# A change to a kernel

A Trainium2 kernel in Tile. Each change is traced through the code before it is run; then its result is given, and at the end why.

## The inputs

From the reference program:

~~~python
D_MODEL = 1024
BATCH = 1
SEQ = 512
DEPTH = 1
DSA_PATTERNS = ((128, 1), (512, 4), (2048, 16))
DSA_GROUPS = 3
DSA_HEADS = 8
DSA_HEAD_DIM = 64
DSA_WIDTH = DSA_HEADS * DSA_HEAD_DIM
DSA_BLOCK = 128
ROPE_THETA = 10000.0
GDN_HEADS = 8
GDN_KEY_DIM = 64
GDN_VAL_DIM = 64
GDN_K_WIDTH = GDN_HEADS * GDN_KEY_DIM
GDN_V_WIDTH = GDN_HEADS * GDN_VAL_DIM
GDN_CONV = 4
GDN_CHUNK = 64
NORM_EPS = 1e-6
IN_SIZES = (
    DSA_GROUPS * 3 * DSA_WIDTH,
    DSA_WIDTH,
    2 * GDN_K_WIDTH + GDN_V_WIDTH,
    GDN_V_WIDTH,
    GDN_HEADS,
    GDN_HEADS,
    D_MODEL,
    D_MODEL,
)
IN_WIDTH = sum(IN_SIZES)
GRID_W = 64
CTX_LEN = 256
HEAD_DIM = D_MODEL // 16
A_HEADS = 4
B_HEADS = 4
C_HEADS = 8
A_WIDTH = A_HEADS * HEAD_DIM
B_WIDTH = B_HEADS * HEAD_DIM
C_WIDTH = C_HEADS * HEAD_DIM
MIX_WIDTH = A_WIDTH + B_WIDTH + C_WIDTH
HGRN_CHUNK = 16
HGRN_F_FLOOR = 1e-20
RWKV_W_RANK = 64
RWKV_A_RANK = 64
RWKV_G_RANK = 128
RWKV_LN_EPS = 64e-5
NA_WIN_ROWS = 8
NA_WIN_COLS = 16
def setup_inputs(seed=0):
    out = dict(first_inputs(seed))
    for name, value in second_inputs(seed + 1).items():
        if name != "x":
            out[name + "_2"] = value
    return out
def setup_inputs(seed=0):
    import zlib
    import numpy as np
    out = dict(_drawn_inputs(seed))
    spreads = {}
    factors = {'gdn_norm_w': 3.034,
     'ctx_2': 13.748,
     'norm1_gain_2': 8.0,
     'norm2_gain_2': 37.808,
     'b_ada_2': 2.973,
     'hgrn_gn_gain_2': 64.0,
     'rwkv_w_up_2': 30.384,
     'rwkv_a0_2': 8.0,
     'rwkv_kk_scale_2': 200.0,
     'rwkv_k_a_2': 8.0,
     'rwkv_ln_gain_2': 200.0,
     'rwkv_ln_bias_2': 200.0,
     'na_q_gain_2': 64.0,
     'na_k_gain_2': 64.0,
     'na_rpb_2': 200.0,
     'b_router_group_2': 64.0,
     'b_router_expert_2': 64.0,
     'c_ctx_2': 6.438,
     'rwkv_w0_2': 8.0}
    for name, (base, spread) in spreads.items():
        noise = np.random.default_rng([zlib.crc32(name.encode()), seed]).standard_normal(out[name].shape)
        drawn = base * np.exp(spread * noise) if base else spread * noise
        out[name] = jnp.asarray(drawn.astype(out[name].dtype))
    for name, factor in factors.items():
        out[name] = (out[name] * factor).astype(out[name].dtype)
    return out
~~~

## The kernel

This version passes the check below. Parts that the changes do not touch are left out, as marked.

~~~python
from contextlib import ExitStack
import numpy as np
import concourse.bacc as _bacc
import concourse.bass as bass
import concourse.tile as tile
from concourse import mybir
from concourse.bass_utils import run_bass_kernel_spmd
F32 = mybir.dt.float32
F32R = mybir.dt.float32r
I32 = mybir.dt.int32
AF = mybir.ActivationFunctionType
OP = mybir.AluOpType
AX = mybir.AxisListType
PSUM = bass.MemoryType.PSUM
P = 128
T = 512
D = 1024
KD = 8
TC = 256
NEG = -1e30
class Pack:
    def __init__(self):
        self.at, self.parts, self.n = {}, [], 0
# ... lines 24 to 28 left out
        self.at[name] = (self.n, a.shape[1])
# ... lines 30 to 32 left out
        return np.ascontiguousarray(np.concatenate(self.parts, 1).astype(np.float32, copy=False))
def rows(v):
    return np.ascontiguousarray(np.asarray(v).reshape(-1, P).T)
def chunk_t(W):
    K, N = W.shape
    return np.ascontiguousarray(W.reshape(K // P, P, N // P, P).transpose(2, 1, 0, 3).reshape(N // P, P, K))
def chunk_r(W):
    K, N = W.shape
# ... lines 41 to 217 left out
class Kern:
# ... lines 219 to 221 left out
    def name(self, s):
        self.n += 1
        return f"{s}_{self.n}"
# ... lines 225 to 230 left out
    def split(self, raw, n, hi=None, lo=None, pool=None, tag="w", lo_engine=None):
        nc = self.nc
        if hi is None:
            hi = pool.tile([P, n], F32R, tag=tag + "hi", name=self.name("hi"))
        if lo is None:
            lo = pool.tile([P, n], F32R, tag=tag + "lo", name=self.name("lo"))
# ... lines 237 to 241 left out
        raw = self.wp.tile([P, n], F32, tag="wraw", name=self.name("wraw"), bufs=self.wraw_bufs)
        getattr(self, "wq", nc.sync).dma_start(raw, src)
        return self.split(raw, n, pool=self.wp, tag="w", lo_engine=lo_engine)
# ... lines 245 to 247 left out
        nc.tensor.matmul(ps, lh, rh, start=start, stop=False, **kw)
        nc.tensor.matmul(ps, lh, rl, start=False, stop=False, **kw)
        nc.tensor.matmul(ps, ll, rh, start=False, stop=stop, **kw)
    def gemm_t(self, src, h, kd=KD, m=P, ncol=T):
        hi, lo = self.weights(src, kd * m)
        ps = self.gp.tile([P, T], F32, tag="g", name=self.name("g"))
# ... lines 254 to 257 left out
    def block1_norm(self):
# ... lines 259 to 271 left out
        ps = self.gp.tile([P, T], F32, tag="g", name=self.name("g"))
# ... lines 273 to 278 left out
        nc.tensor.matmul(ps, ones, s, start=True, stop=True)
        self.rsqrt(rstd, ps, 1e-6)
        hi = self.pp.tile([P, KD, T], F32R, name="h1hi", tag="res")
        lo = self.p1.tile([P, KD, T], F32R, name="h1lo")
# ... lines 283 to 291 left out
        nc.scalar.activation(out, out, AF.Exp, scale=-0.5)
# ... lines 293 to 306 left out
    def gdn(self):
        nc, gw = self.nc, self.gw
        I = self.I
# ... lines 310 to 314 left out
        ps = self.gp.tile([P, T], F32, tag="g", name=self.name("g"))
# ... lines 316 to 324 left out
        nc.scalar.activation(e, e, AF.Exp, scale=-1.0)
# ... lines 326 to 424 left out
        B = self.dy.tile([P, 1, 32, 32], F32, tag="g4", name="gB", bufs=2)
# ... lines 426 to 438 left out
        S = None
        for c in range(8):
# ... lines 441 to 479 left out
            if c < 7:
                S = Sn
# ... lines 482 to 563 left out
    def dsa(self):
# ... lines 565 to 570 left out
        for g in range(3):
            vt = [self.dx.tile([P, T], F32, tag="dv", name=self.name("dv"), bufs=5) for _ in range(4)]
            for hf in range(2):
                pv = [self.gp.tile([P, 2, 256], F32, tag="g", name=self.name("g")) for _ in range(2)]
                for kk in range(2):
                    wh, wl = self.weights(I["w_v"][4 * g + 2 * hf + kk])
                    for i in range(4):
                        for k in range(4 * kk, 4 * kk + 4):
                            cs = slice((k % 4) * 256, (k % 4) * 256 + 256)
                            hh, hl = (self.perm(x[:, k, :], g, i) for x in self.h1)
# ... lines 581 to 587 left out
            for p in range(4):
# ... lines 589 to 603 left out
                for b in range(2):
                    h, r = 2 * p + b, slice(64 * b, 64 * b + 64)
                    hv = slice(64 * h, 64 * h + 64)
                    for i0 in range(0, 4, 2 if g == 0 else 4):
# ... lines 608 to 610 left out
                        for i in range(i0, i0 + (2 if g == 0 else 4)):
                            if g == 0:
                                lo = 0 if i else P
# ... lines 614 to 657 left out
        M = dw.tile([8, T], F32, tag="draw", name="dM", bufs=2)
# ... lines 659 to 672 left out
        for g in range(3):
            hi, lo = (self.dx.tile([8, T], F32R, tag=n, name=self.name("dwt"), bufs=b) for n, b in (("dv", 5), ("dp", 3)))
# ... lines 675 to 688 left out
    def block1_tail(self):
        nc, gw, dw, I = self.nc, self.gw, self.dw, self.I
        parts = []
        for src, o, hl in ((I["w_gz"], self.ob, "AT"), (I["w_z"], self.oa, "do")):
            if hl == "do":
                hi, lo = ([self.dy.tile([P, T], F32R, tag="do", name=self.name("ma"), bufs=12) for _ in range(4)] for _ in range(2))
            else:
                t = [self.dy.tile([P, 2, T], F32R, tag="AT", name=self.name("mb"), bufs=4) for _ in range(4)]
                hi, lo = ([t[2 * a + p // 2][:, p % 2, :] for p in range(4)] for a in range(2))
# ... lines 698 to 745 left out
        for ps, s in ((p2, sums[1]), (p1, sums[0])):
# ... lines 747 to 751 left out
        nc.scalar.activation(r2, r2, AF.Exp, scale=-0.5)
# ... lines 753 to 756 left out
        ps = self.gp.tile([P, T], F32, tag="g", name=self.name("g"))[:, :TC]
# ... lines 758 to 765 left out
    def c(self, name, rows=P):
        o, n = self.cat[name]
        return self.cst[:rows, o:o + n]
    def v(self, name, rows=P):
# ... lines 770 to 789 left out
    def block2_in(self):
# ... lines 791 to 799 left out
        hi, lo = (p2.tile([P, KD, TC], F32R, name=n) for n in ("hchi", "hclo"))
        A = self.tw.tile([P, KD], F32, name="modAc")
# ... lines 802 to 804 left out
        hi, lo = (p2.tile([P, KD, T], F32R, name=n) for n in ("hlhi", "hllo"))
        A = self.tw.tile([P, KD], F32, name="modAl")
# ... lines 807 to 809 left out
        self.hl = (hi, lo)
        nc.sync.dma_start(self.r1d, self.r1)
        V = nc.vector
# ... lines 813 to 816 left out
        ps = self.gp.tile([P, T], F32, tag="g", name=self.name("g"))[:3 * KD, :P]
        nc.tensor.transpose(ps, self.mod2, self.c("ident"))
        row = self.tw.tile([3 * KD, P], F32, name="mod2r")
        nc.scalar.activation(row, ps, AF.Copy)
        self.mod2d = self.dp.tile([3, D], F32, name="mod2d")
# ... lines 822 to 829 left out
    def gemm2(self, src, lat=True, ctx=True):
        hi, lo = self.weights(src)
# ... lines 832 to 842 left out
    def rwkv_in(self):
# ... lines 844 to 850 left out
        def mix(ch, out, ctx=True):
            for ps, n, o in zip(self.gemm2(I["w_rw"][ch], ctx=ctx), (TC, T), (0, TC if ctx else 0)):
                if ps is None:
                    continue
                raw, nb = self.rtmp(n + 2), self.rtmp(n)
# ... lines 856 to 880 left out
        self.nc.scalar.activation(out, x, AF.Tanh, scale=0.5)
# ... lines 882 to 884 left out
    def rwkv(self):
# ... lines 886 to 905 left out
        nc.scalar.activation(kk, kk, AF.Ln, scale=float(2 ** 20))
        nc.scalar.activation(kk, kk, AF.Exp, scale=-0.5, bias=self.eps(10 * float(np.log(2))))
# ... lines 908 to 915 left out
        def front(j):
# ... lines 917 to 934 left out
            es, si = tmp(T), tmp(T)
# ... lines 936 to 981 left out
            B = rw.tile([P, 32, 32], F32, tag="rB", name=self.name("rB"), bufs=2)
# ... lines 983 to 1075 left out
        ready = front(0)
        for i in range(6):
            now = ready
            first = self.tc.cur_priority
            if i < 5:
                ready = front(i + 1)
# ... lines 1082 to 1106 left out
    def tokens_of(self, src, n, h, tiles):
        banks = [self.gp.tile([P, 2, 256], F32, tag="g", name=self.name("g")) for _ in range((len(tiles) + 1) // 2)]
        for kk in range(2):
            wh, wl = self.weights(src[kk])
            for i, (hh, hl) in enumerate(tiles):
                for k in range(4 * kk, 4 * kk + 4):
                    cs = slice((k % 4) * 256, (k % 4) * 256 + 256)
                    last = i % 2 == 1 or i == len(tiles) - 1
                    self.mm3(banks[i // 2][:, i % 2, :], (hh(k), hl(k)), (wh[:, cs], wl[:, cs]),
# ... lines 1116 to 1119 left out
    def project(self):
        nc, I = self.nc, self.I
        N = 768
# ... lines 1123 to 1130 left out
        tiles = self.token_tiles(self.hc, 2) + self.token_tiles(self.hl, 4)
# ... lines 1132 to 1136 left out
        def rows(dst, i, o):
            nc.sync.dma_start(dst[256 * i:256 * i + 256].rearrange("(a p) d -> p a d", p=P), o)
        def window_rows(hf, i, o):
            if i == 0:
                return rows(self.nvd[:, 256 * hf:256 * hf + 256], 0, o)
            for a in range(2):
                for q in range(2):
                    nc.sync.dma_start(self.nvw[2 * hf + q, 2 * a:2 * a + 2, :, i - 1, :].rearrange("r c d -> (r c) d"),
                                      o[:, a, P * q:P * q + P])
        def columns(src, dst, ctx=None, func=AF.Copy):
            pc, pl = self.gemm2(src, ctx=ctx is not None)
            o = st(T if ctx is None else N)
            if ctx is not None:
# ... lines 1150 to 1169 left out
        for hf in range(2):
            tokens(I["w_nv"][2 * hf:2 * hf + 2], lambda i, o: window_rows(hf, i, o))
        tokens(I["w_hi"], lambda i, o: rows(self.hvd, i, o))
        l = self.v("lb")
        lb, nb = (self.gs.tile([P, 4], F32, name=n) for n in ("hlb", "hnb"))
        nc.vector.tensor_sub(lb, l, l)
        nc.scalar.activation(lb, lb, AF.Exp)
        nc.vector.reciprocal(nb, lb)
        nc.vector.tensor_mul(lb, lb, nb)
        nc.vector.tensor_sub(lb, lb, lb)
        nc.vector.tensor_scalar(nb, lb, -1.0, 1.0, OP.mult, OP.add)
        for p in range(2):
            columns(I["w_hg"][p], self.hqd[p])
        for p in range(2):
            for d in range(2):
# ... lines 1185 to 1187 left out
                for o, sign in ((f, 1.0), (k, -1.0)):
                    for x, t in zip((o[:, :TC], o[:, TC:]), ps):
                        nc.scalar.activation(x, t, AF.Sigmoid, scale=sign)
                nc.vector.tensor_scalar(f, f, nb[:, c:c + 1], lb[:, c:c + 1], OP.mult, OP.add)
                nc.vector.tensor_scalar(k, k, nb[:, c:c + 1], None, OP.mult)
# ... lines 1193 to 1196 left out
    def hgrn(self):
# ... lines 1198 to 1203 left out
        pairs = [([], [], hw.tile([P, T], F32, tag="hq", name=self.name("hq"), bufs=2),
                  hw.tile([P, T], F32, tag="hg", name=self.name("hg"), bufs=2)) for _ in range(2)]
        for p, (lf, kx, q, sgt) in enumerate(pairs):
            for d in range(2):
                lf.append(hw.tile([P, N], F32, tag="hlf", name=self.name("hlf"), bufs=4))
                nc.sync.dma_start(lf[d], self.hfd[p, d])
            nc.sync.dma_start(q, self.hqd[p])
            for d in range(2):
                kx.append(hw.tile([P, N], F32, tag="hk", name=self.name("hk"), bufs=4))
# ... lines 1213 to 1220 left out
        for lf, *_ in pairs:
            for x in lf:
                nc.vector.tensor_scalar(x, x, 1e-20, None, OP.max)
                nc.scalar.activation(x, x, AF.Ln, scale=8.0)
                nc.vector.tensor_scalar(x, x, float(np.log(8.0)), None, OP.subtract)
        outs = []
        for p, (lf, kx, q, sgt) in enumerate(pairs):
            L = slice(TC, N)
            kt = [hw.tile([P, 6, P], F32, tag="hkt", name=self.name("hkt"), bufs=4) for _ in range(2)]
# ... lines 1230 to 1253 left out
            EF, EB = (hw.tile([P, T], F32, tag="hE", name=self.name("hE"), bufs=4) for _ in range(2))
            PT = [hw.tile([P, 4, P], F32, tag="hPT", name=self.name("hPT"), bufs=4) for _ in range(2)]
            def scores(Q, K, level):
                ps = [psum().rearrange("p (j x) -> p j x", j=4) for _ in range(2)]
# ... lines 1258 to 1262 left out
                for b in range(2):
                    if level is None:
# ... lines 1265 to 1312 left out
            S = hw.tile([P, 2, 4, 64], F32, tag="hS", name=self.name("hS"), bufs=2)
            for d in range(2):
# ... lines 1315 to 1322 left out
                for i, c in enumerate(order[1:5], 1):
                    dst = S[:, d, order[i + 1] - 2, :]
# ... lines 1325 to 1327 left out
            for b in range(2):
                r = slice(64 * b, 64 * b + 64)
                for j in range(4):
# ... lines 1331 to 1333 left out
                    for d, x in enumerate((PF, SB)):
                        nc.tensor.matmul(pi[r, cs], S[r, d, j, :], x[r, cs], start=d == 0, stop=d == 1)
            o, sq = (hw.tile([P, T], F32, tag="ho", name=self.name("ho"), bufs=4) for _ in range(2))
# ... lines 1337 to 1339 left out
            outs.append((o, sq))
        pn = []
        for o, sq in outs:
            pn.append(psum())
# ... lines 1344 to 1346 left out
        for p, (o, sq) in enumerate(outs):
            nc.scalar.activation(sq, sq, AF.Exp, scale=-0.5)
# ... lines 1349 to 1351 left out
    def na(self):
# ... lines 1353 to 1368 left out
        def prepare(p):
# ... lines 1370 to 1373 left out
            for a in range(2):
# ... lines 1375 to 1383 left out
                if a:
# ... lines 1385 to 1387 left out
                    out.append(k)
                else:
                    q = nw.tile([P, 4, 8, 16], F32, tag="nq", name=self.name("nq"), bufs=2)
                    o, g = q, gr
                    out.append(q.rearrange("p j r c -> p j (r c)"))
# ... lines 1393 to 1399 left out
            bias = nw.tile([P, 2, 3, 256], F32, tag="nb", name=self.name("nb"), bufs=2)
# ... lines 1401 to 1404 left out
        after, self.tc.cur_priority = self.tc.cur_priority, self.soon
        ready = prepare(0)
# ... lines 1407 to 1409 left out
        def scores(p, j, b):
            nonlocal ready
            if j + b == 0:
                work[p] = (*ready, nw.tile([P, 4, 2, 3], F32, tag="nst", name=self.name("nst"), bufs=2))
                if p < 3:
                    ready = prepare(p + 1)
# ... lines 1416 to 1422 left out
            nc.vector.tensor_tensor_reduce(out=pr[:, :256], in0=ps[:, :256], in1=bias[:, b, (0, 1, 1, 2)[j], :],
                                           scale=1.0, scalar=NEG, op0=OP.add, op1=OP.max, accum_out=s(0))
# ... lines 1425 to 1439 left out
        def values(p, j, b, pT):
# ... lines 1441 to 1456 left out
            hi, lo = (gr(u[:, 4 + p, :]) for u in self.mixed)
            pt = pt.rearrange("p (j r c) -> p j r c", j=4, c=16)
            nc.scalar.activation(hi, pt, AF.Copy)
            nc.vector.tensor_sub(lo, pt, hi.bitcast(F32))
# ... lines 1461 to 1470 left out
    def out_start(self):
        nc, I, tl, op = self.nc, self.I, self.tl, self.op
        x = self.x = tl.tile([P, KD, T], F32, name="x1b")
        r1 = op.tile([P, T], F32, name="r1b")
        nc.sync.dma_start(r1, self.r1d)
        self.rsqrt(r1, r1, 1e-6)
        for k in range(KD):
            nc.sync.dma_start(x[:, k, :], self.x1d[k])
            nc.vector.scalar_tensor_tensor(x[:, k, :], x[:, k, :], self.v("final_w")[:, k:k + 1], r1, OP.mult, OP.mult)
        self.g2 = self.pc3.tile([P, D], F32, name="g2row")
        nc.sync.dma_start(self.g2, self.mod2d[2].partition_broadcast(P))
        self.mod8 = self.pc3.tile([P, 2, KD], F32, name="mod8")
        nc.sync.dma_start(self.mod8, self.mod2d[0:2].rearrange("a (p k) -> p a k", k=KD))
        wr = op.tile([P, KD, 36], F32, name="wr")
        nc.sync.dma_start(wr, I["w_r"])
        wide = lambda a, n: self.mod2[:, 8 * a:8 * a + 8, None].to_broadcast([P, KD, n])
        self.wrA = tl.tile([P, KD, 36], F32, name="wrA")
        nc.gpsimd.tensor_mul(self.wrA, wr, wide(0, 36))
        bs = op.tile([P, KD, P], F32, name="spread")
        nc.gpsimd.tensor_mul(bs, self.c("ones")[:, None, :].to_broadcast([P, KD, P]), wide(1, P))
        ps = self.gp.tile([P, T], F32, tag="g", name=self.name("g"))[:, :36]
        for k in range(KD):
            nc.tensor.matmul(ps, bs[:, k, :], wr[:, k, :], start=k == 0, stop=k == KD - 1)
        self.bw = tl.tile([P, 36], F32, name="bw")
        nc.vector.tensor_add(self.bw, ps, self.v("b_r"))
    def out_projection(self, a, b):
# ... lines 1497 to 1504 left out
        if n < 4:
            wc = []
            for k in range(a, b):
                raw = op.tile([P, KD, P], F32, tag="woraw", name=self.name("wo"), bufs=2)
                nc.sync.dma_start(raw, I["w_o2"][:, :, k * P:(k + 1) * P].rearrange("m p c -> p m c"))
                wc.append(self.split(raw, 0, *(op.tile([P, KD, P], F32R, tag="wo" + u, name=self.name("wo" + u), bufs=2)
                                               for u in "hl")))
# ... lines 1512 to 1519 left out
    def tail(self):
        nc, tc, tl, x = self.nc, self.tc, self.tt, self.x
        V = nc.vector
        self.h2 = [[self.hp.tile([P, D], F32R, name=self.name("h2")) for _ in range(2)] for _ in range(4)]
        row = lambda i, hf: x[:, 4 * hf:4 * hf + 4, i * P:(i + 1) * P]
        pl = self.tnp.tile([P, 4, 128], F32, tag="tn", name="tlg")
# ... lines 1526 to 1535 stand in the diff
                q, o = tl.tile([P, 4, P], F32, tag="nq", name=self.name("nq"), bufs=2), sums[:, hf, i:i + 1]
                if hf and i < 3:
                    nc.scalar.activation(q, ps[i], AF.Square, scale=D ** -0.5, accum_out=o)
                    rest.append((row(i, hf), ps[i]))
                    continue
                if hf:
                    V.tensor_copy(row(i, hf), ps[i])
                else:
                    nc.scalar.activation(row(i, hf), ps[i], AF.Copy)
                V.tensor_tensor_reduce(out=q, in0=row(i, hf), in1=row(i, hf), scale=1.0 / D, scalar=0.0, op0=OP.mult,
                                       op1=OP.add, accum_out=o)
        def put(hf):
# ... lines 1548 to 1560 stand in the diff
        for _ in range(3):
            V.tensor_mul(t, r, r)
            V.scalar_tensor_tensor(t, s, -0.5, t, OP.mult, OP.mult)
            V.scalar_tensor_tensor(r, t, 1.5, r, OP.add, OP.mult)
        lg = tl.tile([P, 4, 36], F32, name="lg")
        V.tensor_mul(lg, pl[:, :, :36], r[:, :, None].to_broadcast([P, 4, 36]))
        V.tensor_add(lg, lg, self.bw[:, None, :].to_broadcast([P, 4, 36]))
        last, slots = self.route(lg)
        for o, ps in rest:
# ... lines 1570 to 1579 stand in the diff
        W = self.c("rt_iota")
        iota = lambda n, o=0: W[:, o:o + n]
        def t(*s, dt=F32):
            return tl.tile([P, *s], dt, name=self.name("ro"))
        def pick(p, n):
# ... lines 1585 to 1610 left out
        V.scalar_tensor_tensor(p2, o1, -2.0, pe, OP.mult, OP.add)
        o2, m2 = pick(p2, 8)
        M = t(2, 4, 32)
        for j, o in enumerate((o1, o2)):
# ... lines 1615 to 1621 stand in the diff
        V = nc.vector
        W = self.c("rt_iota")
        iota = lambda n, o=0: W[:, o:o + n]
        pr = self.tlp.tile([P, T], F32, tag="tp", name="trk", bufs=5)[:, :160].rearrange("p (a e) -> p a e", e=32)
        flat = lambda ap: ap.rearrange("p a e -> p (a e)")
        kw = dict(stop=False, skip_group_check=True)
        nc.tensor.matmul(flat(pr[:, 0:4]), self.c("rt_tri"), flat(A), start=True, **kw)
        for n in (4, 3, 2, 1):
            nc.tensor.matmul(flat(pr[:, 5 - n:5]), self.c("ones"), flat(A[:, 0:n]), start=False, stop=n == 1, skip_group_check=True)
        both = lambda ap: ap[:, None].to_broadcast([P, 2, 4, 32])
        def picked(src):
            tt, dst = tl.tile([P, 2, 4, 32], F32, tag="pick", name=self.name("pick"), bufs=1), t(8)
            V.tensor_mul(tt, M, both(src))
            V.tensor_reduce(dst, tt.rearrange("p j t e -> p (j t) e"), AX.X, OP.add)
            return dst
        ej = picked(iota(32)[:, None, :].to_broadcast([P, 4, 32]))
        rk = picked(pr[:, 0:4])
# ... lines 1639 to 1641 left out
        V.scalar_tensor_tensor(key, ej, 64.0, key, OP.mult, OP.add)
        return lambda: self.tables(lg, mg, m1, m2, M, both, picked, softmax_den, t, pr, ej, rk)
    def tables(self, lg, mg, m1, m2, M, both, picked, softmax_den, t, pr, ej, rk):
        nc, tl, pp = self.nc, self.tt, self.pc3
        V = nc.vector
        W = self.c("rt_iota")
        iota = lambda n, o=0: W[:, o:o + n]
        _, gw, _ = softmax_den(lg[:, :, 0:4], mg, 4)
# ... lines 1650 to 1665 left out
        oj = picked(off[:, None, :].to_broadcast([P, 4, 32]))
# ... lines 1667 to 1671 left out
        V.scalar_tensor_tensor(oj, oj, 31.0, ej, OP.add, OP.subtract)
        V.tensor_scalar(f, f, 0.0, None, OP.is_gt)
        V.tensor_mul(oj, oj, f)
        V.tensor_add(ej, ej, oj)
        C, rh = t(8, 48), t(8, 2, 48)
        V.tensor_tensor(C, iota(48)[:, None, :].to_broadcast([P, 8, 48]), ej[:, :, None].to_broadcast([P, 8, 48]), OP.is_equal)
# ... lines 1678 to 1680 left out
        pt = self.tlp.tile([P, T], F32, tag="tp", name="ttab", bufs=5)[:, :96]
        for j in range(2):
            c = slice(4 * j, 4 * j + 4)
            S = tl.tile([P, 4, 2, 64], F32, tag="slot", name=self.name("slot"), bufs=1)
            V.tensor_tensor(S, iota(64)[:, None, None, :].to_broadcast([P, 4, 2, 64]),
                            rk[:, c, None, None].to_broadcast([P, 4, 2, 64]), OP.is_equal)
            for i in range(4 * j, 4 * j + 4):
                nc.tensor.matmul(pt, S[:, i - 4 * j].rearrange("p b s -> p (b s)"), rh[:, i].rearrange("p a c -> p (a c)"),
# ... lines 1689 to 1699 left out
        c16, eo = tl.tile([P, 16, 32], F32, tag="slot", name="c16", bufs=1), t(16)
# ... lines 1701 to 1709 left out
        ov = tl.tile([64, 16, 2], I32, name="ovs")
# ... lines 1711 to 1713 left out
        ow = tl.tile([P, 16], F32, name="ows")
# ... lines 1715 to 1718 left out
    def after_split(self):
        es = ExitStack()
        if self.ready:
            es.enter_context(self.tc.issue_after(self.split_hi.ins))
            es.enter_context(self.tc.issue_after(self.split_lo.ins))
        return es
    def picked(self, q):
        nc = self.nc
        at = self.hp.tile([P, 8], F32, tag="at", name=self.name("at"), bufs=2)
        nc.vector.tensor_scalar(at, self.key, -128.0 * q, None, OP.add)
        S, S1 = (self.hp.tile([P, 4, P], F32R, tag=n, name=self.name(n), bufs=b) for n, b in (("S", 2), ("S1", 1)))
# ... lines 1730 to 1736 stand in the diff
        tr = lambda: self.trp.tile([P, 4, P], F32, tag="tr", name=self.name("tr"), bufs=2)
        g = self.hp.tile([P, D], F32, tag="xg", name=self.name("xg"), bufs=1)
        for h in range(2):
            c = slice(512 * h, 512 * h + 512)
            ps = tr().rearrange("p k t -> p (k t)")
            for i in range(4):
                for a in range(2):
                    nc.tensor.matmul(ps[:n], S[:, i, :n], self.h2[i][a][:, c], start=i + a == 0, stop=i + a == 4)
            with self.after_split():
                nc.scalar.activation(g[:n, c], ps[:n], AF.Copy)
            yield
        fs = []
        for h in range(2):
            ps = tr()
            for k in range(4):
                nc.tensor.transpose(ps[:, k, :n], g[:n, 4 * h + k::8], self.c("ident")[:n, :n])
            f = self.hp.tile([P, 4, P], F32, tag="xf", name=self.name("xf"), bufs=2)
            A, B = (self.mod8[:, a, 4 * h:4 * h + 4, None].to_broadcast([P, 4, n]) for a in range(2))
            with self.after_split():
                nc.vector.tensor_mul(f[:, :, :n], ps[:, :, :n], A)
            add.tensor_add(f[:, :, :n], f[:, :, :n], B)
            fs.append(f.rearrange("p k (b s) -> p k b s", s=64)[:, :, :nb])
            yield
        for h, f in enumerate(fs):
            o = xw[:, 4 * h:4 * h + 4]
            with self.after_split():
                nc.scalar.activation(o[:, :, :nb, 0, :], f, AF.Copy)
                nc.vector.tensor_sub(o[:, :, :nb, 1, :], f, o[:, :, :nb, 0, :].bitcast(F32))
            yield
    def rows_at(self, idx):
        nc = self.nc
        S = self.hp.tile([P, 4, P], F32R, tag="S", name=self.name("S"), bufs=2)
        at = self.hp.tile([P, 8], F32, tag="at", name=self.name("at"), bufs=2)[:64]
        nc.vector.tensor_copy(at[:, 4:5], idx)
        eq = self.hp.tile([P, D], F32, tag="xg", name=self.name("xe"), bufs=1)[:64, :T].rearrange("s (i t) -> s i t", t=P)
        ps = self.trp.tile([P, 4, 2, 64], F32, tag="tr", name=self.name("tr"), bufs=2)
# ... lines 1773 to 1775 left out
            nc.tensor.transpose(ps[:, i, 0], eq[:, i], self.c("ident")[:64, :64])
        nc.scalar.activation(S[:, :, :64], ps[:, :, 0], AF.Copy)
        return S
    def load(self, src):
        raw = self.er.tile([P, 2048], F32, tag="er", name=self.name("er"), bufs=self.er_bufs)
        self.nc.sync.dma_start(raw, src)
        return raw
    def start(self, srcs):
        self.srcs, self.raws, self.ready, self.side = srcs, [], [], iter(())
        while len(self.raws) < min(self.er_bufs, len(srcs)):
            self.raws.append(self.load(srcs[len(self.raws)]))
    def ahead_to(self, i):
        while len(self.ready) < min(i, len(self.srcs)):
            j = len(self.ready)
            if j == len(self.raws):
                self.raws.append(self.load(self.srcs[j]))
            self.ready.append(self.piece(self.raws[j]))
    def stream(self):
        for i in range(len(self.srcs)):
            self.ahead_to(i + self.ahead + 1)
            next(self.side, None)
            yield self.ready[i]
    def piece(self, raw):
        nc, n = self.nc, 512 * self.parts
        hi, lo = (self.hl.tile([P, n], F32R, tag="m" + u, name=self.name("e" + u), bufs=self.hl_bufs) for u in ("hi", "lo"))
        self.split_hi = nc.scalar.activation(hi, raw[:, :n], AF.Copy)
        self.split_lo = nc.vector.tensor_sub(lo, raw[:, :n], hi.bitcast(F32))
        return [[u[:, 512 * i:512 * i + 512] for u in ((hi, lo) if i < self.parts else (raw,))] for i in range(4)]
    def times(self, ps, x, part, start, stop):
        for w in part:
            self.nc.tensor.matmul(ps, x if w.dtype == F32R else x.bitcast(F32), w, start=start and w is part[0],
                                  stop=stop and w is part[-1])
    def joined(self, ps, scale=None):
        nc, mo = self.nc, self.mo
        a = mo.tile([64, T], F32, tag="mj", name=self.name("ej"), bufs=3)
        with self.after_split():
            nc.scalar.activation(a, ps[64:128], AF.Copy, **({} if scale is None else {"scale": scale[64:128]}))
        o = mo.tile([64, T], F32, tag="ms", name=self.name("es"), bufs=5)
        if scale is None:
            nc.vector.tensor_add(o, ps[0:64], a)
        else:
            nc.vector.scalar_tensor_tensor(o, ps[0:64], scale[0:64], a, OP.mult, OP.add)
        return o
    def expert_in(self, pieces, xs):
        nc = self.nc
        gu = []
        for a in range(2):
            ps = self.mop.tile([P, T], F32, tag="gu", name=self.name("gu"), bufs=4)
            for h in range(2):
                for k, part in enumerate(next(pieces)):
                    self.times(ps, xs(4 * h + k), part, h + k == 0, h == 1 and k == 3)
            gu.append(self.joined(ps))
            if a == 0:
                nc.scalar.activation(gu[0], gu[0], AF.Silu)
        nc.gpsimd.tensor_mul(gu[0], gu[0], gu[1])
        return gu[0]
    def expert_out(self, pieces, hid, w, idx):
        nc, mo = self.nc, self.mo
        pt = self.trp.tile([P, 4, 2, 64], F32, tag="tr", name=self.name("tr"), bufs=2)
        for k in range(4):
            nc.tensor.transpose(pt[:, k, 0, :], hid[:, k::4], self.c("ident")[:64, :64])
        hs = mo.tile([P, 4, 2, 64], F32R, tag="mh", name=self.name("eh2"), bufs=2)
        nc.scalar.activation(hs[:, :, 0, :], pt[:, :, 0, :], AF.Copy)
        nc.vector.tensor_sub(hs[:, :, 1, :], pt[:, :, 0, :], hs[:, :, 0, :].bitcast(F32))
        py = [self.mop.tile([P, T], F32, tag="y", name=self.name("py"), bufs=2) for _ in range(2)]
        for h in range(2):
            for i, part in enumerate(next(pieces)):
                k = 2 * h + i // 2
                self.times(py[i % 2], hs[:, k].rearrange("p a s -> p (a s)"), part, k == 0, k == 3)
        y = mo.tile([64, D], F32, tag="my", name=self.name("ey"), bufs=2)
        for n in range(2):
            o = self.joined(py[n], w)
            nc.gpsimd.tensor_mul(y[:, n * T:n * T + T], o, self.g2[:64, n * T:n * T + T])
        nc.gpsimd.indirect_dma_start(out=self.O["out_0"], out_offset=bass.IndirectOffsetOnAxis(ap=idx, axis=0), in_=y,
                                     in_offset=None, bounds_check=T - 1, oob_is_err=False, compute_op=OP.add)
    def weight_piece(self, e):
        I = self.I
        def src(i):
            w = I[("w_eg", "w_eu", "w_ed")[i // 2]]
            w = w[e] if isinstance(e, int) else w[bass.ds(e, 1)].rearrange("a p n -> (a p) n")
            return w[:, (i % 2) * 2048:(i % 2) * 2048 + 2048]
        return src
    def all_pieces(self):
        srcs = []
        for e in range(33):
            srcs += [self.weight_piece(e)(i) for i in range(4 if e < 32 else 0)]
            srcs += [self.weight_piece(e - 1)(i) for i in range(4, 6 if e else 4)]
        return srcs
    def experts(self):
        mo = self.mo
# ... lines 1866 to 1872 stand in the diff
            pass
        pieces = self.stream()
        last = None
        for e in range(33):
            hid = None
            if e < 32:
                q, b = e // 2, e % 2
                if b == 0 and q < 15:
                    self.side = take(q + 1)
                hid = self.expert_in(pieces, lambda k: xw[q][:, k, b].rearrange("p a s -> p (a s)"))
            if e:
                self.expert_out(pieces, last, self.wt[:, e - 1:e], self.si[:64, e - 1:e])
            last = hid
    def more_experts(self):
        nc, tc, mo = self.nc, self.tc, self.mo
        n = nc.values_load(self.eoi[0:1, 16:17], min_val=0, max_val=16)
        with tc.For_i(0, n, 1) as i:
            et = mo.tile([1, 1], I32, tag="oe", name="oe", bufs=1)
            nc.sync.dma_start(et, self.eod[:, bass.ds(i, 1)])
            e = nc.values_load(et[0:1, 0:1], engines=[mybir.EngineType.SP], min_val=0, max_val=31)
            ix = mo.tile([64, 2], I32, tag="oi", name="oi", bufs=1)
            nc.sync.dma_start(ix, self.ovi[bass.ds(i, 1)].rearrange("a s b -> (a s) b"))
            w = mo.tile([P, 1], F32, tag="ow", name="ow", bufs=1)
            nc.sync.dma_start(w, self.ovw[bass.ds(i, 1)].rearrange("a s -> (a s)")[:, None])
            xw = mo.tile([P, KD, 1, 2, 64], F32R, tag="xw", name="oxw", bufs=1)
            self.ready = []
            for _ in self.rows_of(xw, self.rows_at(ix[:, 0:1]), 64, nc.vector):
                pass
            self.start([self.weight_piece(e)(i) for i in range(6)])
            pieces = self.stream()
            hid = self.expert_in(pieces, lambda k: xw[:, k, 0].rearrange("p a s -> p (a s)"))
            self.expert_out(pieces, hid, w, ix[:, 1:2])
    def run(self):
# ... lines 1906 to 1908 left out
        def pool(es, name, bufs=1, **kw):
            p = es.enter_context(tc.tile_pool(name=name, bufs=bufs, **kw))
            setattr(self, name, p)
        nc = self.nc
        with ExitStack() as es:
            pool(es, "kp")
            pool(es, "dp", space=bass.MemoryType.DRAM)
            self.mix = self.dp.tile([KD, P, T], F32, name="mix")
            pool(es, "pc")
            ew = es.enter_context(ExitStack())
            pool(ew, "wp", 2)
            right = es.enter_context(ExitStack())
            pool(right, "pp", side="right")
# ... lines 1922 to 1932 left out
            with ExitStack() as e2:
# ... lines 1934 to 1940 left out
                right = es.enter_context(ExitStack())
                pool(right, "rw", side="right")
                for n, b in (("rmp", 2), ("rcp", 2)):
                    pool(right, n, b, space=PSUM, side="right")
# ... lines 1945 to 1949 left out
            pool(es, "pc3")
            self.cst, self.cat = self.pc3.tile([P, C3.n], F32, name="c3"), C3.at
            nc.gpsimd.dma_start(self.cst, self.I["c3"])
            self.wq = nc.sync
            left = es.enter_context(ExitStack())
# ... lines 1955 to 1957 left out
            with ExitStack() as e2:
                pool(e2, "hw", side="right")
                pool(e2, "hmp", 4, space=PSUM, side="right")
                self.hgrn()
            with ExitStack() as e2:
                e3 = e2.enter_context(ExitStack())
                pool(e3, "tl", side="right")
                e4 = e3.enter_context(ExitStack())
                pool(e4, "op", side="right")
                pool(e4, "wp", 2, side="right")
                pool(e4, "gp", 3, space=PSUM, side="right")
                self.mixed = tuple(self.op.tile([P, KD, T], F32R, name=n) for n in ("mxh", "mxl"))
                self.na()
                self.out_start()
                for a, b in ((0, 4), (4, 6), (6, 7), (7, 8)):
                    self.out_projection(a, b)
                left.close()
                self.er_bufs, self.hl_bufs, self.ahead, self.parts = 8, 3, 2, 3
                pool(e2, "er")
                self.start(self.all_pieces())
                e4.close()
                pool(e2, "hl")
                pool(e2, "hp")
                pool(e2, "trp", space=PSUM)
                self.ahead_to(2)
                with ExitStack() as e4:
                    pool(e4, "tnp", space=PSUM)
                    pool(e4, "tlp", space=PSUM)
                    pool(e4, "tt", side="right")
                    self.tail()
                e3.close()
                with ExitStack() as e3:
                    pool(e3, "mo")
# ... lines 1991 to 1993 left out
def kernel(**inputs):
# ... lines 1995 to 1997 left out
    I = {k: nc.dram_tensor(f"in_{k}_dram", v.shape, mybir.dt.from_np(v.dtype), kind="ExternalInput").ap()
         for k, v in arrays.items()}
    O = {"out_0": nc.dram_tensor("out_0_dram", (T, D), F32, kind="ExternalOutput").ap()}
# ... lines 2001 to 2003 left out
    return r.results[0]["out_0_dram"].reshape(1, T, D).astype(np.float32, copy=False)
~~~

## The check

Each version is built for the chip and then run in the instruction-level simulator with its race detector on. The run must end, and the outputs must be finite and agree with the reference within bounds. A version can fail by a data race, a semaphore race, a deadlock, NaN or inf, wrong values, a read of memory that it has not written, or a refusal by the build. The simulator fills memory that was never written with NaN and refuses most reads of bytes that still belong to an earlier tile. Tile gives a tile its slot at its first write; tiles of one tag take their slots in the order in which the code first writes them, while other ready work may be reordered; a deadlock over slots is found when the kernel is built.

## Change 1, to the kernel above

~~~diff
--- before.py
+++ after.py
@@ -1526,10 +1526,12 @@
         sums = tl.tile([P, 2, 4], F32, name="nsq")
         rest = []
         for hf in range(2):
-            ps = [self.tlp.tile([P, 4, P], F32, tag="tp", name=self.name("tp"), bufs=5) for _ in range(4)]
+            ps = [(self.tlp if hf or i > 1 else self.trp).tile([P, 4, P], F32, tag="tp" if hf or i > 1 else "tr",
+                                                               name=self.name("tp"), bufs=5 if hf or i > 1 else 2) for i in range(4)]
             for m in range(4 * hf, 4 * hf + 4):
                 for i in range(4):
                     nc.tensor.transpose(ps[i][:, m % 4], x[:, m, i * P:(i + 1) * P], self.c("ident"))
+                for i in range(4):
                     nc.tensor.matmul(pl[:, i, :36], x[:, m, i * P:(i + 1) * P], self.wrA[:, m, :],
                                      start=m == 0 and i == 0, stop=m == KD - 1 and i == 3, skip_group_check=True)
             for i in range(4):
@@ -1548,13 +1550,12 @@
             for i in range(4):
                 nc.sync.dma_start(self.O["out_0"][i * P:(i + 1) * P, 512 * hf:512 * hf + 512].rearrange("t (k p) -> t k p", p=P),
                                   row(i, hf))
-        def rows():
-            for hf in range(2):
-                for i in range(4):
-                    hi, lo = (u[:, 512 * hf:512 * hf + 512].rearrange("t (k p) -> t k p", p=P) for u in self.h2[i])
-                    nc.scalar.activation(hi, row(i, hf), AF.Copy, scale=r[:, i:i + 1])
+        def rows(hf):
+            for i in range(4):
+                hi, lo = (u[:, 512 * hf:512 * hf + 512].rearrange("t (k p) -> t k p", p=P) for u in self.h2[i])
+                nc.scalar.activation(hi, row(i, hf), AF.Copy, scale=r[:, i:i + 1])
+                with tc.issue_after(self.route_end.ins):
                     V.scalar_tensor_tensor(lo, row(i, hf), r[:, i:i + 1], hi.bitcast(F32), OP.mult, OP.subtract)
-        put(0)
         s, r, t = (tl.tile([P, 4], F32, name=n) for n in ("nss", "nr", "nt2"))
         V.scalar_tensor_tensor(s, sums[:, 0], 1e-6, sums[:, 1], OP.add, OP.add)
         V.tensor_scalar(r.bitcast(I32), s.bitcast(I32), -0.5, 1597463007.0, OP.mult, OP.add)
@@ -1570,10 +1571,12 @@
             nc.scalar.activation(o, ps, AF.Copy)
         put(1)
         tables = slots()
+        rows(0)
         with tc.issue_after(last.ins):
-            rows()
+            rows(1)
         self.first = self.picked(0)
-        tables()
+        with tc.issue_after(self.split_lo.ins), tc.issue_after(self.slots_end.ins):
+            tables()
     def route(self, lg):
         nc, tl, pp = self.nc, self.tt, self.pc3
         V = nc.vector
@@ -1615,7 +1618,7 @@
             V.tensor_mul(M[:, j].rearrange("p t (g e) -> p t g e", g=4), og[:, :, :, None].to_broadcast([P, 4, 4, 8]),
                          o[:, :, None, :].to_broadcast([P, 4, 4, 8]))
         A = t(4, 32)
-        V.tensor_add(A, M[:, 0], M[:, 1])
+        self.route_end = V.tensor_add(A, M[:, 0], M[:, 1])
         return last, lambda: self.slots(lg, mg, m1, m2, M, A, softmax_den, t)
     def slots(self, lg, mg, m1, m2, M, A, softmax_den, t):
         nc, tl, pp = self.nc, self.tt, self.pc3
@@ -1730,7 +1733,7 @@
         for j, o in enumerate((S1, S)):
             nc.vector.tensor_tensor(o, self.c("rt_iota")[:, None, :].to_broadcast([P, 4, P]),
                                     at[:, 4 * j:4 * j + 4, None].to_broadcast([P, 4, P]), OP.is_equal)
-        nc.vector.tensor_add(S, S.bitcast(F32), S1.bitcast(F32))
+        self.slots_end = nc.vector.tensor_add(S, S.bitcast(F32), S1.bitcast(F32))
         return S
     def rows_of(self, xw, S, n, add):
         nc, nb = self.nc, n // 64
@@ -1866,7 +1869,8 @@
         xw = {}
         def take(q):
             xw[q] = (mo if q % 2 else self.hp).tile([P, KD, 2, 2, 64], F32R, tag="xw", name=self.name("xw"), bufs=1)
-            S = self.picked(q) if q else self.first
+            with self.after_split():
+                S = self.picked(q) if q else self.first
             yield
             yield from self.rows_of(xw[q], S, P, self.nc.gpsimd if q else self.nc.vector)
         for _ in take(0):
~~~

### Trace

1. The hunks, in order.
- H1: for `hf == 0`, `ps[0]` and `ps[1]` move from `tlp` tag `tp` (5 slots) to `trp` tag `tr` (2 slots); transposes and `pl` matmuls get separate `i` loops.
- H2: `rows` takes `hf`; its VectorE instruction is queued behind `route_end`; the line `put(0)` is removed.
- H3: `rows(0)` leaves `issue_after(last.ins)`; `tables()` is queued behind `split_lo` and `slots_end`.
- H4: the add into `A` is named `route_end`.
- H5: the add into `S` is named `slots_end`.
- H6: `picked(q)` in `take` runs inside `after_split()`.

2. H1, pool and shape. `trp` is opened with `pool(e2, "trp", space=PSUM)` before `self.tail()`, so it exists. A tile `[P, 4, P]` fp32 is 4·128·4 = 2048 bytes per partition, one bank. The other `tr` tiles are `[P, 4, P]` and `[P, 4, 2, 64]`, also 2048 bytes, and all say `bufs=2`. Banks during `tail`: `trp` 2, `tnp` 1 (`pl`, 2048 bytes), `tlp` 5, total 8, as before the change. The writer is TensorE, the readers ScalarE and VectorE, all legal on PSUM.

3. H1, slots. Can a slot wait close a cycle? `hf = 0`: `ps[0]`, `ps[1]` take both `tr` slots, `ps[2]`, `ps[3]` take two `tp` slots. All four are released by `nc.scalar.activation(row(i, hf), ps[i], AF.Copy)`. `hf = 1` needs four `tp` slots: three are free and the fourth comes from an `hf = 0` copy that waits only on `hf = 0` work. `ps[3]` is released by `V.tensor_copy`; `ps[0..2]` are held in `rest` until the copies after `route`. `trk` and `ttab` then find free slots. The next `tr` user is `rows_of` in `experts`, traced after both copies. Demand on `tp` fell from 8 tiles to 6 in this loop, and no cycle forms.

4. H1, accumulation in `pl`. The order of the `pl` matmuls is unchanged: (m=0,i=0) with `start`, (0,1), (0,2), (0,3), on to (7,3) with `stop`. Region `i` is columns 128·i to 128·i+35 of the one bank. The Trainium skill, PSUM — Partial Sum Buffer, states that a first matmul clears the written-bits of its own bank only, and that later matmuls overwrite where the bit is clear. So (0,1..3) overwrite, m = 1..7 add, and the transposes, which write other banks, leave these bits alone. The copies into `row(i, 0)` overwrite `x[:, 0:4, ...]` and are traced after the matmuls of m = 0..3 that read it, so the write-after-read is tracked.

5. H2, what `put` writes. Its body is
`nc.sync.dma_start(self.O["out_0"][i * P:(i + 1) * P, 512 * hf:512 * hf + 512]..., row(i, hf))` for `i` in 0..3.
With `hf = 0` it covers rows 0–127, 128–255, 256–383, 384–511 and columns 0–511. With `hf = 1` it covers the same rows and columns 512–1023. The two calls together wrote the whole `(512, 1024)` output with the residual rows. After the change only `put(1)` is called. H3 adds `rows(0)`, whose name is similar, but it writes `self.h2[i]` in SBUF, not `out_0`.

6. Does anything else write columns 0–511 of `out_0`? Lines 1526–1535, 1548–1560 and 1570–1579 of `tail` stand in the diff, and no other `put(0)` appears there or in the printed remainder of `tail`. The only other printed access is in `expert_out`:
`indirect_dma_start(out=self.O["out_0"], ..., in_=y, ..., compute_op=OP.add)`, with `y` of shape `[64, D]`, so all 1024 columns of each addressed row. The Trainium skill, DMA: Bandwidth & Descriptors, says that an accumulating DMA reads its destination and writes it afterwards. The first such DMA is at `e = 1` in `experts` (expert 0, index `self.si[:64, 0:1]`), a middle one at `e = 16`, the last at `e = 32`. Each reads columns 0–511 of its tokens' rows, bytes that no printed instruction has written.

7. What those bytes hold. `out_0_dram` is an `ExternalOutput` in DRAM, not a pool tile, so no earlier tile owns the bytes. Never-written memory holds NaN in the simulator. NaN plus a finite `y` is NaN, and every later add keeps it. A row that no expert addresses also keeps its fill. The left half of the output is therefore NaN on every schedule. Lines 1991–1993 and 2001–2003, the end of `run` and the launch, are left out; how the output buffer is handed in is not shown.

8. Waits that leave with `put(0)`. Its four DMAs read `row(i, 0)` and wrote `out_0`. The later accumulates lose a dependency on those writes, but no access remains to race with. `put(1)` still precedes the accumulates in the trace on the same tensor. The accumulates themselves are untouched by the diff.

9. H2 to H4, names. `route_end` is set in `self.route(lg)`, called before either `rows`. `slots_end` is set by `self.picked(0)` on the line above its use. `split_lo` is set in `piece`, called by `self.ahead_to(2)` before `tail`. All three are VectorE instructions traced before the blocks that name them, so each new edge points backwards in trace order.

10. H3, data. `rows(0)` reads `row(i, 0)`, written in the `hf = 0` trip, and `r`, written by three Newton steps earlier. `rows(1)` reads `row(0..2, 1)`, written by the `rest` copies above it, and `row(3, 1)` from `V.tensor_copy`. `h2[i]` gets columns 0–511 and 512–1023, complete. `rows(0)` on ScalarE may now run before `last`; it holds no shared slot, since `h2` tiles have unique names.

11. H3, could the new edges on `tables()` block? `split_lo` needs `er` and `hl` slots: pieces 0 and 1 of `hl_bufs` 3, loads 8 of `er_bufs` 8, available once earlier pools close. `slots_end` needs `key`, written in `slots` before `tables`, and the first slots of `at`, `S`, `S1`. Neither depends on `tables`.

12. H6. For `q = 0` the block traces nothing. For `q ≥ 1`, `next(self.side, None)` runs right after `ahead_to`, so `picked(q)` queues behind the newest split, piece i+2. That split needs the `hl` slot of piece i−1, whose matmuls were traced earlier and use `xw` of an earlier `q`. The `with` block ends before the first `yield`, so no other instruction is caught. `S` with 2 slots: `picked(q)` waits for the readers of `picked(q−2)`, already traced.

13. Weighing. The slot, bank and ordering changes close in steps 2–4 and 8–12, so the build should succeed and the run should end. The removed `put(0)` leaves columns 0–511 of `out_0` without a first write, and the accumulate adds onto the NaN fill, on every schedule. A report as a read of unwritten memory ranks second. The forecast is NaN in the output.

Verdict before the run: it produces NaN or inf (chance of passing: 3 in 100).

### Result

The version produced NaN or inf.

~~~text
output 0 (1, 512, 1024): relative error nan (under 2e-2 is asked for); farthest at (0, 0, 0): nan for -60.421669006347656; 262144 of 524288 elements are not finite
~~~

## Trying a fix

Steps 5 to 7 found this fault. The 262144 non-finite elements of 524288 equal 512 rows times columns 0–511, and (0, 0, 0) lies in that half. A repair must supply `put(0)` after the `hf` loop; its old place precedes every accumulate.

~~~diff
--- before.py
+++ after.py
@@ -1557,4 +1557,5 @@
                 with tc.issue_after(self.route_end.ins):
                     V.scalar_tensor_tensor(lo, row(i, hf), r[:, i:i + 1], hi.bitcast(F32), OP.mult, OP.subtract)
+        put(0)
         s, r, t = (tl.tile([P, 4], F32, name=n) for n in ("nss", "nr", "nt2"))
         V.scalar_tensor_tensor(s, sums[:, 0], 1e-6, sums[:, 1], OP.add, OP.add)
~~~

`put(0)` writes the residual's columns 0–511 for all 512 rows, and the accumulates wait for it as they did before the change. It allocates no tile and only reads `row(i, 0)`, which `rows(0)` also only reads. The slot moves and new queue edges stay. The remaining risk is a fault hidden by the NaN, perhaps in the right half or in a left-out line, but those 262144 elements were finite, so a pass is likely. Chance of passing: 94 in 100.

The patched version passed the check.

The pass confirms that `put(0)` was the missing first write of columns 0–511 and that the forecast's feared second fault did not appear; the patched version was not run on a chip. The patch cures the fault. It gives up only the change's deletion of that call; the slot moves, `rows(hf)` and the new ordering edges stay, though no run tested any of them alone. No other printed place needs mending.

## Why change 1 failed

Every byte that a DMA accumulates into must hold its start value before the first add to it; here that value is the residual. The Trainium skill, DMA: Bandwidth & Descriptors, states that an accumulating DMA reads its destination and writes it later. Before the change, `put(0)` and `put(1)` supplied that value, both traced ahead of the first add.

A chip would be harmed too (not run): by the code, the left half lacks the residual term whatever the buffer held before.

The trace in hindsight. The forecast was right, and by the real cause. Step 5 decided it, by expanding the indices of `put` and by telling the new `rows(0)` apart from the deleted `put(0)`; steps 6 and 7 carried that through to NaN. Step 6 is wrong in two details that do not change the outcome. It calls the DMA at `e = 32` the last; that is so within `experts`, but `more_experts` also calls `expert_out`, with the same add. It also says that each add reads bytes that no printed instruction has written; that holds for the first add to a row, while a later add to the same row reads what the earlier add wrote.

Step 7 left open how the output buffer is handed in, since those lines are left out. The failing result settles it as far as this fault goes: the left half was not zeroed, and no refusal of the read came first. Step 11 rested partly on left-out lines for where `key` is first written. Step 12 says that the matmuls of piece i−1 use `xw`; where `picked(q)` is traced, that piece, if there is one, is the second piece of the preceding `expert_out`, whose matmuls read `hs`. They are traced earlier all the same, so the conclusion of the step stands. Both versions built and ran to the end, so the new ordering edges of steps 9–12 closed no cycle in this build.

To carry over. When a change deletes or reorders calls around an output that later DMAs accumulate into, list the rows and columns that each remaining plain write covers and check that every byte which is added into or returned gets its start value, from such a write or from an initialised buffer, before the first add to that byte. A new call with a similar name and argument, such as `rows(0)` beside a deleted `put(0)`, has to be checked by its destination.
